# A change to a kernel

A Trainium2 kernel in raw Bass. Each change is traced through the code before it is run; then its result is given, and at the end why.

## The inputs

From the reference program:

~~~python
D_MODEL = 1024
BATCH = 1
SEQ = 256
DEPTH = 2
SSM_GROUP = 16
SSM_GROUPS = 32
SSM_WIDTH = SSM_GROUP * SSM_GROUPS
SSM_STATE = 64
N_HEADS = 8
HEAD_DIM = 64
V_DIM = 2 * HEAD_DIM
QK_WIDTH = N_HEADS * 2 * HEAD_DIM
ATTN_WIDTH = N_HEADS * V_DIM
Q_BLOCK = 128
ROPE_THETA = 10000.0
IN_COLS = SSM_WIDTH + 2 * QK_WIDTH + ATTN_WIDTH + 2 * D_MODEL
SPLITS = [SSM_WIDTH,
          SSM_WIDTH + QK_WIDTH,
          SSM_WIDTH + 2 * QK_WIDTH,
          SSM_WIDTH + 2 * QK_WIDTH + ATTN_WIDTH,
          SSM_WIDTH + 2 * QK_WIDTH + ATTN_WIDTH + D_MODEL]
D_FF = 2816
N_EXPERTS = 8
TOP_K = 2
N_DENSE = (DEPTH + 1) // 2
N_MOE = DEPTH // 2
EPS = 1e-6
SUBLN_EPS = 1e-5
kernel_name = 'hybrid_s5_diffattn_moe_trunk'
~~~

The reference program's inputs, by name, type and shape:

~~~text
x: float32 [1, 256, 1024]
positions: int32 [1, 256]
mix_norm: float32 [2, 1024]
w_in: float32 [2, 1024, 5632]
ssm_lambda_re: float32 [2, 32, 64]
ssm_lambda_im: float32 [2, 32, 64]
ssm_log_dt: float32 [2, 32]
ssm_b_re: float32 [2, 32, 64, 16]
ssm_b_im: float32 [2, 32, 64, 16]
ssm_c_re: float32 [2, 32, 16, 64]
ssm_c_im: float32 [2, 32, 16, 64]
ssm_d: float32 [2, 32, 16]
w_glu: float32 [2, 512, 512]
b_glu: float32 [2, 512]
lambda_q1: float32 [2, 64]
lambda_k1: float32 [2, 64]
lambda_q2: float32 [2, 64]
lambda_k2: float32 [2, 64]
subln: float32 [2, 128]
w_proj_ssm: float32 [2, 512, 1024]
w_proj_attn: float32 [2, 1024, 1024]
w_out: float32 [2, 1024, 1024]
ffn_norm: float32 [2, 1024]
dense_w_gate: float32 [1, 1024, 2816]
dense_w_up: float32 [1, 1024, 2816]
dense_w_down: float32 [1, 2816, 1024]
router_w: float32 [1, 1024, 8]
moe_w_gate: float32 [1, 8, 1024, 2816]
moe_w_up: float32 [1, 8, 1024, 2816]
moe_w_down: float32 [1, 8, 2816, 1024]
final_norm: float32 [1024]
~~~

## The kernel

This version passes the check below. Parts that the changes do not touch are left out, as marked.

~~~python
import math
from contextlib import ExitStack
import numpy as np
import concourse.bass as bass
from concourse import mybir
F32 = mybir.dt.float32
F32R = mybir.dt.float32r
BF16 = mybir.dt.bfloat16
I32 = mybir.dt.int32
U32 = mybir.dt.uint32
ALU = mybir.AluOpType
ACT = mybir.ActivationFunctionType
AX_X = mybir.AxisListType.X
P = 128
SEQ, D, DEPTH = 256, 1024, 2
NT = SEQ // P
KD = D // P
GROUPS, GCH, STATE = 32, 16, 64
PAIRS = GROUPS * STATE // P
SSM_W = GROUPS * GCH
CT = SSM_W // P
LAGS = 4
BLK = SEQ // LAGS
# ... lines 24 to 30 left out
DOUBLINGS = [1 << n for n in range(6)]
# ... lines 32 to 46 left out
PAIR_OF = [0, 1, 0, 1, 0, 1, 0, 0, 0, 3, 0, 3, 0, 3, 1, 0, 3, 1]
# ... lines 48 to 142 left out
def trunk(nc, t):
    ctx = ExitStack()
    with ctx:
        here = [(nc.sbuf_base + 63) // 64 * 64]
        def at(name, shape, dt, addr):
            return nc.alloc_sbuf_tensor_at(name, list(shape), dt, offset=addr)
# ... lines 149 to 153 left out
        def sb(name, shape, dt=F32):
            a = here[0]
            here[0] += size(shape, dt)
            return at(name, shape, dt, a)
# ... lines 158 to 161 left out
        def sem(name):
            return ctx.enter_context(nc.semaphore(name))
        x = sb("x_tok", [P, NT, D])
# ... lines 165 to 167 left out
        raw = sb("w_raw", [P, NRAW, SLOT])
        wh = sb("w_hi", [P, NW, SLOT], F32R)
        wl = sb("w_lo", [P, NW, SLOT], F32R)
        ident = sb("ident", [P, P])
        identb = sb("identb", [P, P], BF16)
        maskb = sb("maskb", [P, P], BF16)
        cosT = sb("rope_cos", [P, NT, 32])
        sinT = sb("rope_sin", [P, NT, 32])
        nsinT = sb("rope_nsin", [P, NT, 32])
        cols = sb("columns", [P, COLUMNS])
# ... lines 178 to 181 left out
        bglu = column("b_glu", DEPTH * CT, l=DEPTH)
        dlag = column("ssm_d", DEPTH * PAIRS, l=DEPTH)
        lre = column("lam_re", DEPTH * PAIRS, l=DEPTH)
        lim = column("lam_im", DEPTH * PAIRS, l=DEPTH)
        ldt = column("log_dt", DEPTH * PAIRS, l=DEPTH)
        nlam = sb("minus_lambda", [P, DEPTH])
        mhalf = sb("minus_half", [P, 4])
        s5m = sb("s5_mag", [P, DEPTH, PAIRS])
        s5c = sb("s5_cos", [P, DEPTH, PAIRS])
        s5s = sb("s5_sin", [P, DEPTH, PAIRS])
# ... lines 192 to 198 stand in the diff
        nb = sb("exp_bias", [P, 4])
        sm = sb("exp_sum", [P, 4])
        rs = sb("exp_rsum", [P, 4])
        c2 = sb("second_map_coef", [P, 2])
        oeps = sb("o_eps", [P, 4])
        oss = sb("o_stat", [P, 2])
        oms = sb("o_mean", [P, 2])
        ors = sb("o_rstd", [P, 2])
        lamP = sb("lambda_powers", [P, 2, LAGS + 1, DEPTH * PAIRS])
        lamC = lamP[:, :, 1:LAGS + 1, :]
        gP = sb("zoh_powers", [P, 2, LAGS, DEPTH * PAIRS])
        w4 = sb("block_turn", [P, 2, DEPTH * PAIRS])
        m4 = sb("block_mag", [P, DEPTH * PAIRS])
        delta = sb("delta16", [P, GCH])
        U4 = sb("uT_lags", [P, PAIRS, BLK])
        a_q, a_k, a_v = room(8192), room(8192), room(8192)
        a_u, a_yh, a_yl = room(4096), room(4096), room(4096)
# ... lines 216 to 223 left out
        grow = at("gain_row", [P, D], F32, a_q + 4096)
        xn = at("x_normed", [P, NT, D], F32, a_v)
        uS = at("uT_by_lag", [P, LAGS, CT, BLK], F32, a_u)
        zT = at("zT_by_lag", [P, LAGS, CT, BLK], F32, a_u)
        ySh = at("yS_hi", [P, CT, SEQ], F32R, a_yh)
        ySl = at("yS_lo", [P, CT, SEQ], F32R, a_yl)
        tab = at("s5_turns", [P, 2, PAIRS, BLK], F32, a_tab)
# ... lines 231 to 234 left out
        Dd = at("s5_d_diag", [P, PAIRS, GCH], F32, a_tab + 30720)
        gs = at("gate_ssm", [P, NT, D], F32, a_tab)
        ga = at("gate_attn", [P, NT, D], F32, a_tab + 8192)
        yBh = at("yB_hi", [P, KD, SEQ], F32R, a_tab + 16384)
        yBl = at("yB_lo", [P, KD, SEQ], F32R, a_tab + 24576)
        RI = at("s5_r", [P, 2, 4 * BLK], F32, a_rr)
        AB = at("s5_products", [P, 2, 2, 4 * BLK], F32, a_rr + 4096)
        SS = at("s5_states", [P, 2, 2, 4 * BLK], F32, a_rr + 8192)
        dec = at("s5_decay", [P, PAIRS, BLK], F32, a_rr + 12288)
        pw1 = at("setup_tmp1", [P, PAIRS, LAGS, GCH], F32, a_rr)
# ... lines 245 to 250 stand in the diff
        ropeA = at("rope_a", [P, 512], F32, a_att)
        ropeB = at("rope_b", [P, 512], F32, a_att + 2048)
        ropeC = at("rope_c", [P, 512], F32, a_att + 4096)
        prob = at("prob", [P, 2, 384], F32, a_att)
        wT = at("attn_wT", [P, 384], F32, a_att + 3072)
        osq = sb("o_square_out", [P, 256])
        osb = at("o_tok", [P, 256], F32, a_att + 4608)
        Braw = at("s5_b_raw", [P, 2, PAIRS, GCH], F32, a_att + 2048)
        act_t = at("act_ff", [P, 2 * SEQ], F32, a_q)
        sg = at("silu_g", [P, 2 * SEQ], F32, a_q + 2048)
        aTh = at("actT_hi", [P, 2, 2, SEQ], F32R, a_u)
        aTl = at("actT_lo", [P, 2, 2, SEQ], F32R, a_yh)
# ... lines 263 to 271 left out
        ysh = at("y_slots_hi", [P, D], F32R, a_yh)
        ysl = at("y_slots_lo", [P, D], F32R, a_yl)
        S = at("select", [P, NT, P], F32, a_att)
# ... lines 275 to 344 left out
        PS = ctx.enter_context(nc.psum_tensor("psum", [P, 8, 512], F32))
        def bank(b):
            return PS[:, b, :]
        s_raw = [sem(f"raw_landed{p}") for p in range(NR)]
        s_hi, s_lo, s_used = sem("w_hi_ready"), sem("w_lo_ready"), sem("w_used")
        s_x0, s_set, s_cols, s_c, s_b = sem("x_landed"), sem("rows_landed"), sem("columns_landed"), sem("c_landed"), sem("b_landed")
        s_lam = sem("lambda_rows_landed")
        s_gf, s_rw, s_out = sem("final_gain_landed"), sem("router_landed"), sem("out_stored")
        s_pool, s_dve, s_actc = sem("pool_step"), sem("dve_step"), sem("act_step")
        s_const = sem("constants_ready")
        s_q1, s_lams, s_lame = sem("decay_angle_ready"), sem("lambda_sums_ready"), sem("lambda_exp_ready")
# ... lines 356 to 362 stand in the diff
        s_acc, s_accA, s_accV = sem("acc_written"), sem("acc_taken_act"), sem("acc_taken_dve")
        s_rope = sem("roped")
        s_bu, s_buf, s_rot = sem("bu_written"), sem("bu_taken"), sem("turned_back")
        s_yc, s_yv = sem("y_products"), sem("y_taken")
        s_gsq, s_gin, s_gth, s_yg, s_ygh, s_ygl = (sem("gelu_square"), sem("gelu_inner"), sem("gelu_tanh_ready"),
                                                   sem("gelu_ready"), sem("yS_hi_ready"), sem("yS_lo_ready"))
        s_sc, s_nb, s_ex, s_w = sem("scores_written"), sem("exp_bias_ready"), sem("exp_ready"), sem("attn_w_ready")
        s_osq, s_ors, s_on = sem("o_squared"), sem("o_rstd_ready"), sem("o_normed")
        s_m = sem("m_ready")
        s_alo = sem("actT_lo_ready")
        s_gu, s_sg, s_act = sem("gate_up_written"), sem("silu_ready"), sem("act_ready")
        s_lg, s_route = sem("exp_second_ready"), sem("routed")
        s_M = sem("choices_ready")
# ... lines 376 to 381 stand in the diff
        GU0 = NJ
        USED0, USED_ROUND = 2 * USED_MIX + USED_FFN, SEG - NB
        def acc_count(l, b, q):
            if b < WO0:
                return 2 * (BLOCK_COUNT * l + b) + q + 1
            return 2 * (BLOCK_COUNT * l + WO0) + NT * q + (b - WO0) + 1
        def used(seg, i, r=None):
            if seg in (0, 2):
                blk, h, n = slot_block(i)
                if blk >= WO0 and h == n - 1:
                    return s_acc, acc_count(seg // 2, blk, NT - 1)
# ... lines 393 to 470 left out
            def do(self, ins):
                ins.then_inc(self.s, 1)
                self.n += 1
            def settle(self):
                if self.r is None:
                    self.eng.wait_ge(self.s, self.n)
                else:
                    self.eng.wait_ge(self.s, self.r * self.per + self.n)
        block = ctx.enter_context(nc.Block())
        @block.sync
        def _(sp):
# ... lines 482 to 493 left out
            def load_gain(n):
                sp.dma_start(grow[:, :], t["gain_rows"][n:n + 1, :].to_broadcast([P, D])).then_inc(s_gr, 16)
# ... lines 496 to 498 left out
            def rows(g, q):
                return slice(64 * g + GCH * q, 64 * g + GCH * (q + 1))
# ... lines 501 to 521 left out
            for seg in range(3):
                for i in range(SEG):
# ... lines 524 to 529 left out
                    if (seg, i) == (1, 5):
                        sp.wait_ge(s_xn, 8)
# ... lines 532 to 549 left out
                e = sp.value_load(eI[0:1, bass.ds(r, 1)], min_val=0, max_val=EXPERTS - 1)
                for i in range(LOADED, SEG):
                    load(3, i, round_src(i, e), r)
                e = sp.value_load(eI[0:1, bass.ds(r + 1, 1)], min_val=0, max_val=EXPERTS - 1)
                for i in range(ahead):
                    load(3, i, round_src(i, e), r, ahead=True)
            with sp.Fori(0, rounds - 1) as r:
                load_round(r, LOADED)
            load_round(rounds - 1, RAHEAD)
            o = t["out"].rearrange("(t p) d -> p t d", p=P)
            for q in range(NT):
# ... lines 561 to 569 stand in the diff
            m = m4[:, ls].rearrange("p (q o) -> p q o", o=1)
# ... lines 571 to 582 stand in the diff
            own.do(V.tensor_tensor(u, src[:, 1], wi, ALU.mult))
            own.do(V.tensor_tensor(w, src[:, 0], wi, ALU.mult))
            own.settle()
            own.do(V.tensor_tensor(T[:, 0], T[:, 0], u, ALU.subtract))
            own.do(V.tensor_tensor(T[:, 1], T[:, 1], w, ALU.add))
            own.settle()
        @block.gpsimd
        def _(pool):
            own = Own(pool, s_pool)
            own.do(nc.gpsimd.memset(ident[:, :], 0.0))
            own.do(nc.gpsimd.memset(maskb[:, :], 0.0))
            own.settle()
            own.do(nc.gpsimd.affine_select(out=ident[:, :], in_=ident[:, :], compare_op=ALU.not_equal, fill=1.0,
# ... lines 596 to 600 left out
            nc.gpsimd.tensor_copy(identb[:, :], ident[:, :]).then_inc(s_const, 1)
            def norm_power(n):
                for q in range(NT):
                    a, b = stat[:, 2 * q:2 * q + 1], stat[:, 2 * q + 1:2 * q + 2]
                    pool.wait_ge(s_ss, 4 * n + 2 * q + (1 if n else 2))
                    own.do(nc.gpsimd.tensor_scalar(mean[:, q:q + 1], a, EPS, None, ALU.add))
                    if n:
                        pool.wait_ge(s_ss, 4 * n + 2 * q + 2)
                        own.settle()
                        own.do(nc.gpsimd.tensor_tensor(mean[:, q:q + 1], mean[:, q:q + 1], b, ALU.add))
                    own.settle()
                    nc.gpsimd.tensor_tensor(rstd[:, q:q + 1], mean[:, q:q + 1], mhalf[:, 0:1], ALU.pow).then_inc(s_rstd, 1)
            norm_power(0)
            for l in range(DEPTH):
# ... lines 615 to 620 stand in the diff
                    if 0 <= s - 17 < HEADS:
                        h = s - 17
                        pool.wait_ge(s_osq, HEADS * l + h + 1)
                        own.do(nc.gpsimd.tensor_tensor(oms[:, :], oss[:, :], oeps[:, 2 * (h % 2):2 * (h % 2) + 2], ALU.add))
                        own.settle()
                        nc.gpsimd.tensor_tensor(ors[:, :], oms[:, :], mhalf[:, 0:2], ALU.pow).then_inc(s_ors, 1)
                norm_power(2 * l + 1)
            own.do(nc.gpsimd.memset(belowf[:, :], 1.0))
            own.do(nc.gpsimd.iota(iotai[:, :], pattern=[[1, P]], base=0, channel_multiplier=0))
            own.settle()
            own.do(nc.gpsimd.memset(ones[:, :], 1.0))
# ... lines 632 to 641 left out
        def _(act):
# ... lines 643 to 646 left out
            act.dma_start(grow[:, :], t["gain_rows"][0:1, :].to_broadcast([P, D])).then_inc(s_gr, 16)
            act.dma_start(rows_[:, 0:4 * DEPTH * HD], t["rows"][:, 0:4 * DEPTH * HD].to_broadcast([P, 4 * DEPTH * HD])).then_inc(s_lam, 16)
            def norm_sum(q, c, ready, dst):
                cs = slice(c * 512, (c + 1) * 512)
                act.wait_ge(*ready)
                nc.scalar.activation(dst[:, cs], x[:, q, cs], ACT.Square, scale=D ** -0.5,
                                     accum_out=stat[:, 2 * q + c:2 * q + c + 1]).then_inc(s_ss, 1)
# ... lines 654 to 656 left out
            for q in range(NT):
                nc.scalar.activation(outsq[q][:, :], x[:, q, :], ACT.Square, scale=D ** -0.5,
                                     accum_out=stat[:, 2 * q:2 * q + 1]).then_inc(s_ss, 2)
            def norm_hi(l, which, groups=range(4)):
                for g in groups:
                    n = TR_AT[l, ("h1", "h2")[which], g]
                    q, kh = g // 2, g % 2
                    act.wait_ge(s_tr, n + 1)
                    nc.scalar.activation(hTh[:, 4 * kh:4 * kh + 4, q * P:(q + 1) * P],
# ... lines 666 to 675 left out
            def setup_taken(l, w, h):
                n = TR_AT[l, w, h]
                act.wait_ge(s_tr, n + 1)
# ... lines 679 to 685 left out
            for l in range(DEPTH):
# ... lines 687 to 695 left out
                for s in range(SEG):
# ... lines 697 to 725 left out
                    if 0 <= s - 18 < HEADS:
                        h = s - 18
                        n = TR_AT[l, "oT", h]
                        act.wait_ge(s_tr, n + 1)
# ... lines 730 to 756 left out
                    if s in (6, 8, 10, 12):
                        b = (s - 4) // 2
                        dst = qT if b < 3 else kT
                        for q in range(NT):
                            n = TR_AT[l, "qkT", 2 * b + q]
                            act.wait_ge(s_tr, n + 1)
# ... lines 763 to 765 left out
                    if 0 <= s - 15 < HEADS:
                        h = s - 15
                        act.wait_ge(s_nb, HEADS * l + h + 1)
                        if h:
                            act.wait_ge(s_tr, TR_AT[l, "wT", h - 1] + 1)
# ... lines 771 to 781 left out
                    if s in (28, 30):
                        for g in (s - 28, s - 27):
                            n = TR_AT[l, "mT", g]
                            act.wait_ge(s_tr, n + 1)
# ... lines 786 to 788 left out
                for q, c in ((0, 0), (0, 1), (1, 0)):
                    norm_sum(q, c, (s_accV, ACCV_L * (l + 1) - 3 + 2 * q + c), outsq[q])
# ... lines 791 to 793 left out
                norm_sum(1, 1, (s_accV, ACCV_L * (l + 1)), outsq[1])
                norm_hi(l, 1, [2, 3])
                if l == 1:
                    act.wait_ge(s_ss, 16)
                    act.dma_start(gfin[:, :], t["final_norm"].rearrange("(o d) -> o d", o=1).to_broadcast([P, D])).then_inc(s_gf, 16)
                if l == 0:
# ... lines 800 to 817 left out
                    for q, c in ((0, 0), (0, 1), (1, 0)):
                        norm_sum(q, c, (s_xf, 2 * q + c + 1), outsq[q])
                    norm_hi(1, 0, [0])
                    norm_sum(1, 1, (s_xf, 4), outsq[1])
# ... lines 822 to 830 left out
            for g in range(2):
                n = TR_AT[1, "hs", g]
                act.wait_ge(s_tr, n + 1)
# ... lines 834 to 836 left out
            with act.Fori(0, rounds) as r:
                def written(name):
                    n = TR0 + ROUND_TR.index(name)
                    act.wait_ge(s_tr, r * R_TR + (n + 1))
# ... lines 841 to 864 left out
                    nc.scalar.activation(ysh[:, c * 512:(c + 1) * 512], bank(c), ACT.Copy).then_inc(s_ysh, 1)
            for q in range(NT):
                for c in range(2):
                    norm_sum(q, c, (s_xf, 4 + 2 * q + c + 1), outsq[2 * q])
        @block.vector
        def _(dve):
            own = Own(dve, s_dve)
            V = nc.vector
            def times_gain(n, q, c, ready=None):
                cs = slice(c * 512, (c + 1) * 512)
                if (q, c) == (0, 0):
# ... lines 876 to 886 stand in the diff
                own.do(V.tensor_copy(posf[:, :], posi[:, :]))
                own.settle()
                for q in range(NT):
                    own.do(V.tensor_scalar(ang[:, q * 32:(q + 1) * 32], invf[:, :], posf[:, q:q + 1], None, ALU.mult))
                dve.wait_ge(s_dt, 1)
                own.do(V.tensor_tensor(ang[:, NA:].rearrange("p (l q) -> p l q", l=DEPTH), lim[:, :, :], dtt[:, :, :], ALU.mult))
                V.tensor_tensor(q1[:, :, :], lre[:, :, :], dtt[:, :, :], ALU.mult).then_inc(s_q1, 1)
                own.settle()
                own.do(V.tensor_scalar(angk[:, :], ang[:, :], 1 / (2 * math.pi), ROUND, ALU.mult, ALU.add))
                own.settle()
                own.do(V.tensor_scalar(angk[:, :], angk[:, :], -ROUND, None, ALU.add))
# ... lines 898 to 917 left out
            def constants():
# ... lines 919 to 962 left out
                    own.do(V.tensor_tensor(o[0], t1, t2, ALU.subtract))
                    own.do(V.tensor_tensor(o[1], t3, t4, ALU.add))
                t1, t2, t3, t4 = (flat(a) for a in (q1, q2, q3, q4))
                lam = [(lr[:, d], li[:, d]) for d in range(LAGS + 1)]
                cmul(lam[2], lam[1], lam[1], t1, t2, t3, t4)
                cmul(lam[3], lam[2], lam[1], t1, t2, t3, t4)
                cmul(lam[4], lam[2], lam[2], t1, t2, t3, t4)
                w2 = (flat(dtt), angk[:, 0:DEPTH * PAIRS])
                c1 = (flat(s5c), flat(s5s))
                cmul(w2, c1, c1, t1, t2, t3, t4)
# ... lines 973 to 979 stand in the diff
                       .rearrange("p (d n) -> p d n", d=LAGS) for d in range(2) for a in (pw1, pw2)]
                cmul((gP[:, 0], gP[:, 1]), (lr[:, 0:LAGS], li[:, 0:LAGS]), (fr, fi), *tmp)
                own.settle()
            def b_powers(l, part):
                if part == 0:
                    dve.wait_ge(s_b, 16 * (l + 1))
                ls = slice(l * PAIRS, (l + 1) * PAIRS)
                full = [P, PAIRS, LAGS, GCH]
                br, bi = (Braw[:, c].rearrange("p q (o n) -> p q o n", o=1).to_broadcast(full) for c in range(2))
                gr, gi = (gP[:, c, :, ls].rearrange("p d (q o) -> p q d o", o=1).to_broadcast(full) for c in range(2))
# ... lines 990 to 1002 left out
            def c_powers(l, part):
                ls = slice(l * PAIRS, (l + 1) * PAIRS)
                if part == 0:
                    dve.wait_ge(s_c, 16 * (l + 1))
                    if l == 0:
                        own.do(V.tensor_reduce(delta[:, :], ident[:, :].rearrange("p (r c) -> p c r", c=GCH), AX_X, ALU.add))
# ... lines 1009 to 1036 left out
            def norm_lo(l, which, g):
                n = TR_AT[l, ("h1", "h2")[which], g]
                q, kh = g // 2, g % 2
                dve.wait_ge(s_thi, thi[0] + g + 1)
                at_ = (slice(None), slice(4 * kh, 4 * kh + 4), slice(q * P, (q + 1) * P))
                V.tensor_tensor(hTl[at_], bank(4 + n % 2).rearrange("p (k n) -> p k n", n=P), hTh[at_].bitcast(F32),
                                ALU.subtract).then_inc(s_trf[n % 2], 1)
            def rope(l, b, q):
                blk = BLOCK_COUNT * l + b
                dve.wait_ge(s_acc, 2 * blk + q + 1)
                if b > 1 and q == 0:
                    dve.wait_ge(s_tr, TR_AT[l, "qkT", 2 * (b - 1) + 1] + 1)
# ... lines 1049 to 1052 left out
                cs, sn, ns = cosT[:, q, :], sinT[:, q, :], nsinT[:, q, :]
                bc3 = lambda a: a.rearrange("p (g f) -> p g f", g=1).to_broadcast([P, 8, 32])
                own.do(V.tensor_tensor(Av[:, :, 0, :], src[:, :, 0, :], bc3(cs), ALU.mult))
                own.do(V.tensor_tensor(Av[:, :, 1, :], src[:, :, 1, :], bc3(cs), ALU.mult))
                own.do(V.tensor_tensor(Bv[:, :, 0, :], src[:, :, 1, :], bc3(ns), ALU.mult))
                V.tensor_tensor(Bv[:, :, 1, :], src[:, :, 0, :], bc3(sn), ALU.mult).then_inc(s_accV, 1)
                accv[0] += 1
                dve.wait_ge(s_accV, accv[0])
                own.settle()
                V.tensor_tensor(A[:, :], A[:, :], ropeB[:, :], ALU.add).then_inc(s_rope, 1)
                rp[0] += 1
# ... lines 1064 to 1069 stand in the diff
                bu = bank(6).rearrange("p (c n) -> p c n", c=2)
                A, B = AB[:, 0], AB[:, 1]
                own.do(V.tensor_tensor(A, bu, turn[0], ALU.mult))
                V.tensor_tensor(B, bu, turn[1], ALU.mult).then_inc(s_buf, 1)
                dve.wait_ge(s_buf, QUADS * l + b + 1)
                own.settle()
                own.do(V.tensor_tensor(RI[:, 0], A[:, 0], B[:, 1], ALU.add))
                own.do(V.tensor_tensor(RI[:, 1], A[:, 1], B[:, 0], ALU.subtract))
                own.settle()
                d = dec[:, cs, :].rearrange("p q k -> p (q k)")
                for c in range(2):
# ... lines 1081 to 1093 left out
            def out_block(l, b, tiles=range(NT)):
                pair, cs = PAIR_OF[b], slice(block_column(b), block_column(b) + 512)
                for q in tiles:
                    dve.wait_ge(s_acc, acc_count(l, b, q))
                    src = bank(2 * pair + q)
                    if b < WO0:
                        g_ = gs if b < PA0 else ga
                        i = V.scalar_tensor_tensor(g_[:, q, cs], g_[:, q, cs], 1.0, src, ALU.add, ALU.mult)
                    else:
                        i = V.tensor_tensor(x[:, q, cs], x[:, q, cs], src, ALU.add)
                    i.then_inc(s_accV, 1)
                    accv[0] += 1
            def turns(ns):
                for n in ns:
                    double_turns(own, n)
# ... lines 1109 to 1111 left out
            for q in range(NT):
                times_gain(0, q, 0)
                times_gain(0, q, 1)
                row_scale(0, q)
            dve_split(dve, 0, 0)
            for l in range(DEPTH):
# ... lines 1118 to 1126 left out
                for s in range(SEG):
                    kt = GELU_AT.get(s)
                    yb = bank(7)[:, (kt % 2) * 256:(kt % 2 + 1) * 256] if kt is not None else None
                    if 0 <= s - 17 < HEADS:
                        h = s - 17
                        n = TR_AT[l, "o", h]
                        dve.wait_ge(s_tr, n + 1)
                        if h:
                            dve.wait_ge(s_tr, TR_AT[l, "oT", h - 1] + 1)
                        V.tensor_copy(osb[:, :], bank(4 + n % 2)[:, 0:256]).then_inc(s_trf[n % 2], 1)
                    if 0 <= s - 16 < HEADS:
# ... lines 1138 to 1145 left out
                        for q in range(NT):
                            sl = slice(q * P, q * P + (q + 1) * P)
# ... lines 1148 to 1161 left out
                    if 0 <= s - 16 < HEADS:
                        h = s - 16
                        n = TR_AT[l, "wT", h]
                        dve.wait_ge(s_tr, n + 1)
                        if h:
                            dve.wait_ge(s_tr, TR_AT[l, "o", h - 1] + 1)
# ... lines 1168 to 1186 left out
                    if s == Z_LANDED_AT:
                        dve.wait_ge(s_ygh, 2 * l + 1)
                        V.scalar_tensor_tensor(by_block(ySl), by_lag(zT), 0.5, by_block(ySh).bitcast(F32),
                                               ALU.mult, ALU.subtract).then_inc(s_ygl, 1)
                    if l == 0 and s < 5:
                        split_ahead(dve_split, dve, seg, s)
                    if l == 0 and s == 0:
                        constants()
                    if l == 0 and s == 1:
                        b_powers(0, 0)
                    if l == 0 and s == 2:
# ... lines 1198 to 1208 stand in the diff
                        rope(l, (s - 2) // 2, 0)
                    if s in (5, 7, 9, 11):
                        rope(l, (s - 3) // 2, 1)
                    if s == 23:
                        dve.wait_ge(s_ygh, 2 * (l + 1))
                        V.scalar_tensor_tensor(by_block(ySl), by_lag(zT), 0.25, by_block(ySh).bitcast(F32), ALU.mult,
                                               ALU.subtract).then_inc(s_ygl, 1)
                    if s in (28, 30):
                        for g in (s - 28, s - 27):
                            n = TR_AT[l, "mT", g]
                            thi[0] += 1
# ... lines 1220 to 1224 left out
                    if s in (27, 29):
                        cs = slice(0, 512) if s == 27 else slice(512, 1024)
                        dve.wait_ge(s_accV, accv[0])
                        for q in range(NT):
                            i = V.tensor_tensor(gs[:, q, cs], gs[:, q, cs], ga[:, q, cs], ALU.add)
                        i.then_inc(s_m, 1)
                    if s < SEG - 1 and (l or s >= 5):
                        split_ahead(dve_split, dve, seg, s)
                    if s == 21:
                        dve.wait_ge(s_accA, ACCA_L * l + 2 * sum(1 for k in range(GLU + 1) if k in EVAC_BY_ACT))
                        V.scalar_tensor_tensor(by_lag(zT), by_block(glt), 1.0, by_lag(zT), ALU.add, ALU.mult).then_inc(s_yg, 1)
                def summed(q, c):
                    out_block(l, WO0 + c, [q])
                    return s_accV, accv[0]
# ... lines 1239 to 1247 stand in the diff
                row_scale(n, 1)
                for g in (2, 3):
                    norm_lo(l, 1, g)
                thi[0] += 4
                if l == 0:
                    split_ahead(dve_split, dve, seg, SEG - 1)
                    for j in range(NJ):
                        if j < NJ - 1:
                            split_ahead(dve_split, dve, 1, FFN_AT["g", j + 1] - AHEAD)
                            split_ahead(dve_split, dve, 1, FFN_AT["u", j + 1] - AHEAD)
# ... lines 1258 to 1270 left out
                        if 4 <= j < 10:
                            turns(DOUBLINGS[j - 4:j - 3])
# ... lines 1273 to 1283 left out
                        return s_xf, 2 * q + c + 1
                    for c in range(2):
                        times_gain(2, 0, c, dense_sum(0, c))
                    half = dense_sum(1, 0)
                    row_scale(2, 0)
                    times_gain(2, 1, 0, half)
                    times_gain(2, 1, 1, dense_sum(1, 1))
                    norm_lo(1, 0, 0)
                    row_scale(2, 1)
                    for g in (1, 2, 3):
                        norm_lo(1, 0, g)
# ... lines 1295 to 1302 stand in the diff
                for q in range(NT):
                    i = V.tensor_scalar(S[:, q, :], iota128[:, :], pcol[:, q:q + 1], None, ALU.is_equal)
                    if q:
                        i.then_inc(s_S, 1)
                    else:
                        own.do(i)
            n = TR_AT[1, "logitsT", 0]
            dve.wait_ge(s_tr, n + 1)
            V.tensor_copy(lgT[0:EXPERTS, :], bank(4 + n % 2)[0:EXPERTS, 0:SEQ]).then_inc(s_trf[n % 2], 1)
            n = TR_AT[1, "logits", 0]
            dve.wait_ge(s_tr, n + 1)
# ... lines 1314 to 1344 left out
            dve.wait_ge(s_tr, n + 1)
# ... lines 1346 to 1402 left out
            def scattered(r, last=False):
                for k, (q, c, b) in enumerate(SCATTERS):
# ... lines 1405 to 1407 left out
                    if last:
# ... lines 1409 to 1411 left out
                        cs = slice(c * 512, (c + 1) * 512)
                        V.tensor_tensor(outt[:, q, cs], x[:, q, cs], gfin[:, cs], ALU.mult).then_inc(s_of, 1)
# ... lines 1414 to 1416 left out
            with dve.Fori(0, rounds) as r:
# ... lines 1418 to 1429 left out
                for i in range(SEG):
                    if i == 3:
                        scattered(r)
                        for q in range(NT):
                            n = TR0 + ROUND_TR.index(f"ST{q}")
                            dve.wait_ge(s_tr, r * R_TR + (n + 1))
# ... lines 1436 to 1452 left out
                    if i in LAST_UP[:5] or i == 28:
                        j = LAST_UP.index(i) if i in LAST_UP else 5
                        n = block_width(j)
                        dve.wait_ge(s_sg, r * NB + (GU0 + j + 1))
                        if j == 5:
                            dve.wait_ge(s_tr, r * R_TR + (TR0 + ROUND_TR.index("act4") + 1))
                        V.tensor_tensor(moe_act[:, 0:n], moe_sg[:, 0:n], bank(3 + 4 * (j % 2))[:, 0:n], ALU.mult).then_inc(s_act, 1)
                for c in range(2):
                    dve.wait_ge(s_ysh, r * 2 + (c + 1))
                    V.tensor_tensor(ysl[:, c * 512:(c + 1) * 512], bank(c), ysh[:, c * 512:(c + 1) * 512].bitcast(F32),
                                    ALU.subtract).then_inc(s_ysl, 1)
            assert own.n - base == own.per
# ... lines 1465 to 1471 stand in the diff
            mm = nc.tensor.matmul
            def mm3(out, lh, ll, rh, rl, start, stop):
                mm(out, lh, rh, start=start, stop=False)
                mm(out, ll, rh, start=False, stop=False)
                return mm(out, lh, rl, start=False, stop=stop)
            def tr_bank(n):
                if n >= 2:
                    pe.wait_ge(*freed(n - 2))
                return bank(4 + n % 2)
            def tr_bank_r(r, name):
                n = TR0 + ROUND_TR.index(name)
                pe.wait_ge(*freed(n - 2, r))
                return bank(4 + n % 2)
            def transposes(dst, srcs):
                for k, s in enumerate(srcs):
                    i = nc.tensor.transpose(dst[:, k * P:(k + 1) * P], s, ident[:, :])
                i.then_inc(s_tr, 1)
            def idle_products(n, b=7):
                for _ in range(n):
                    mm(bank(b)[:, 0:P], identb[:, :], maskb[:, :], start=True, stop=True)
            def to_T(l, name, n, groups=range(4)):
                for g in groups:
# ... lines 1494 to 1504 stand in the diff
                if w == "tT":
                    pe.wait_ge(s_e, l + 1)
                halves = [slice(64 * g, 64 * g + 64) for g in range(2)]
                if w == "bT":
                    for k in range(8):
                        for r in halves:
                            i = mm(b[r, k * STATE:(k + 1) * STATE],
                                   Bl[l][r, h // 2, 8 * (h % 2) + k, :, :].rearrange("p d n -> p (d n)"), ident[r, r],
                                   start=(k == 0), stop=(k == 7))
                else:
                    for p in range(PAIRS):
                        for c, E in enumerate((Ere, Ein)):
                            for r in halves:
                                mm(b[r, p * GCH:(p + 1) * GCH], Bl[l][r, c, p, :, :].rearrange("p d n -> p (d n)"), E[r, p, 0, :],
                                   start=(p == 0 and c == 0), stop=False)
                    for r in halves:
                        i = mm(b[r, 0:PAIRS * GCH], ident[r, r], Dd[r, :, :].rearrange("p q n -> p (q n)"), start=False, stop=True)
                i.then_inc(s_tr, 1)
            def between(l, todo):
                for what, h in todo:
                    if what == "scores":
# ... lines 1526 to 1530 left out
                        for q in (1, 0):
                            for c in range(2):
                                n, off = (q + 1) * P, (1 - q) * 256
                                mm(bank(2 + c)[:, off:off + n], qT[c * 64:(c + 1) * 64, h, q * P:(q + 1) * P],
                                   kT[c * 64:(c + 1) * 64, h, 0:n], start=(q == 1), stop=False)
                        for c in range(2):
                            for q in (1, 0):
                                n, off = (q + 1) * P, (1 - q) * 256
                                i = mm(bank(2 + c)[:, off + q * P:off + n], identb[:, :], maskb[:, :],
# ... lines 1540 to 1545 left out
                    elif what == "o":
# ... lines 1547 to 1551 left out
                        mm(b[:, 0:P], wT[:, 0:P], vh[0], start=True, stop=False)
                        mm(b[:, P:2 * P], wT[:, P:2 * P], vh[0], start=False, stop=False)
                        mm(b[:, P:2 * P], wT[:, 2 * P:3 * P], vh[1], start=False, stop=True).then_inc(s_tr, 1)
# ... lines 1555 to 1566 left out
                    elif what == "bu":
# ... lines 1568 to 1573 left out
                        for k in range(4):
                            p = 4 * h + k
                            for c in range(2):
                                for g in range(2):
                                    r = slice(64 * g, 64 * g + 64)
                                    i = mm(bank(6)[r, c * 256 + k * BLK:c * 256 + (k + 1) * BLK], Bt[r, c, p, :], U4[r, p, :],
                                           start=(k == 0 and c == 0), stop=(k == 3 and c == 1))
                        i.then_inc(s_bu, 1)
                    elif what == "y":
# ... lines 1583 to 1588 left out
                        for k in range(4):
                            p = 4 * h + k
                            S = SS[:, h % 2, :, k * BLK:(k + 1) * BLK]
                            for g in range(2):
                                r = slice(64 * g, 64 * g + 64)
                                o = bank(7)[r, y0 + k * BLK:y0 + (k + 1) * BLK]
                                mm(o, Tm[r, p, :, :].rearrange("p j n -> p (j n)"), U4[r, p, :], start=(k == 0), stop=False)
                                mm(o[:, 1:BLK], Ere[r, p, 1:LAGS + 1, :].rearrange("p d n -> p (d n)"), S[r, 0, 0:BLK - 1], start=False, stop=False)
                                i = mm(o[:, 1:BLK], Ein[r, p, 1:LAGS + 1, :].rearrange("p d n -> p (d n)"), S[r, 1, 0:BLK - 1], start=False, stop=(k == 3))
# ... lines 1598 to 1609 left out
            for l in range(DEPTH):
# ... lines 1611 to 1613 left out
                else:
                    idle_products(4)
                    to_T(l, "h1", 2, [0, 1])
                    idle_products(20)
                    to_T(l, "h1", 2, [2, 3])
                    idle_products(16)
                for s in range(SEG - 2):
# ... lines 1621 to 1642 left out
                    if blk in (U_BLOCK, GLU):
                        ah, al = (hTh, hTl) if blk == U_BLOCK else (ySh, ySl)
                        for c in range(CT):
# ... lines 1646 to 1650 left out
                            for kk in range(4):
                                k = 4 * h + kk
                                cs = slice(c * P, (c + 1) * P)
                                i = mm3(o, H[:, kk, cs], L[:, kk, cs], ah[:, k, :], al[:, k, :],
# ... lines 1655 to 1659 left out
                    else:
                        ah, al = ((ySh, ySl) if blk in (PS0, PS0 + 1) else (yBh, yBl) if blk in (PA0, PA0 + 1)
                                  else (hTh, hTl))
                        for q in range(NT):
# ... lines 1664 to 1668 left out
                            for kk in range(4):
                                k = 4 * h + kk
                                tk = slice(q * P, (q + 1) * P)
# ... lines 1672 to 1678 left out
                pe.wait_ge(*freed(TR_AT[l, "mT", 3]))
                for q in range(NT):
                    for s in (SEG - 2, SEG - 1):
                        blk, h, _ = slot_block(s)
                        if (q, s) == (1, SEG - 1):
                            to_T(l, "h2", 2 * l + 1, [0, 1])
                        pe.wait_ge(s_lo, nslot(seg, s) + 1)
                        H, L = parts(seg, s, 4)
                        for kk in range(4):
                            k = 4 * h + kk
                            tk = slice(q * P, (q + 1) * P)
# ... lines 1690 to 1696 stand in the diff
                    pe.wait_ge(*freed(TR_AT[l, "h2", 3]))
                if l == 0:
                    def gate_up2(j):
                        for n, what in enumerate("gu"):
                            i_ = FFN_AT[what, j]
                            if j:
                                pe.wait_ge(s_act, j)
                            pe.wait_ge(s_lo, nslot(1, i_) + 1)
                            H, L = parts(1, i_, KD)
                            for c in range(2):
                                cs = slice(c * P, (c + 1) * P)
                                for k in range(KD):
                                    if (j, n, c, k % 4) == (0, 0, 0, 0):
                                        pe.wait_ge(*freed(TR_AT[0, "h2", 2 + k // 4]))
                                    i = mm3(bank(gate_bank(j) + n)[:, c * SEQ:(c + 1) * SEQ], H[:, k, cs], L[:, k, cs],
# ... lines 1712 to 1741 left out
            i.then_inc(s_tr, 1)
            b = tr_bank(TR_AT[1, "logits", 0])
            pe.wait_ge(*freed(TR_AT[1, "logitsT", 0]))
            for q in range(NT):
                i = nc.tensor.transpose(b[:, q * 8:(q + 1) * 8], lgT[0:EXPERTS, q * P:(q + 1) * P],
                                        ident[0:EXPERTS, 0:EXPERTS])
            i.then_inc(s_tr, 1)
            b = tr_bank(TR_AT[1, "places", 0])
            idle_products(28)
            pe.wait_ge(s_M, 1)
            mm(b[:, 0:8], below[:, :], Mb[:, 0, :], start=True, stop=False)
            mm(b[:, 8:16], onesb[:, :], Mb[:, 0, :], start=False, stop=False)
            mm(b[:, 8:16], below[:, :], Mb[:, 1, :], start=False, stop=False)
            mm(b[:, 16:24], onesb[:, :], Mb[:, 0, :], start=False, stop=False)
            mm(b[:, 16:24], onesb[:, :], Mb[:, 1, :], start=False, stop=True).then_inc(s_tr, 1)
            def gather(b, g):
                for kk in range(4):
                    k = 4 * g + kk
                    for q in range(NT):
                        i = mm(b[:, kk * P:(kk + 1) * P], xn[:, q, k * P:(k + 1) * P], S[:, q, :],
                               start=(kk == 0 and q == 0), stop=(kk == 3 and q == 1))
# ... lines 1763 to 1769 stand in the diff
            pe.wait_ge(*freed(TR_AT[1, "hs", 1]))
            pe.wait_ge(s_route, 1)
            rounds = pe.value_load(rI[0:1, 0:1], min_val=EXPERTS, max_val=MAX_ROUNDS)
            def scatter(r):
                pe.wait_ge(s_ysl, r * 2 + 2)
                for q, c, b in SCATTERS:
                    tk, cs = slice(q * P, (q + 1) * P), slice(c * 512, (c + 1) * 512)
                    mm(bank(b), ST[:, tk], ysh[:, cs], start=True, stop=False)
                    mm(bank(b), ST[:, tk], ysl[:, cs], start=False, stop=True).then_inc(s_scat, 1)
            with pe.Fori(0, rounds) as r:
# ... lines 1780 to 1836 left out
            idle_products(32, b=3)
# ... lines 1838 to 1910 left out
~~~

## The check

Each version is built for the chip and then run in the instruction-level simulator with its race detector on. The run must end, and the outputs must be finite and agree with the reference within bounds. A version can fail by a data race, a semaphore race, a deadlock, NaN or inf, wrong values, a read of memory that it has not written, or a refusal by the build. The simulator fills memory that was never written with NaN and refuses most reads of bytes that still belong to an earlier tile. The race detector takes semaphore waits and drains, with what follows from them, as order. Queue order serves between TensorE's matmuls and transposes, except in the row-tile case below; on another engine it does not order a compute instruction's write after an earlier compute instruction's read, whatever the distance. It also counts as data races, when nothing orders them, two engines on one PSUM bank and 32-partition quadrant, reads included; two matmuls from different row tiles of one tiling mode into one bank and quadrant; and two Pool instructions in which different Q7 cores both read or both write the same 16 partitions, the cores being counted from each operand's start partition. A wait on an engine's compute instruction covers its earlier compute instructions. Most reads of SBUF or PSUM bytes last written under another tensor's name are refused, padding included.

## Change 1, to the kernel above

~~~diff
--- before.py
+++ after.py
@@ -192,7 +192,6 @@
         s5fr = sb("s5_fr", [P, DEPTH, PAIRS])
         s5fi = sb("s5_fi", [P, DEPTH, PAIRS])
         stat = sb("norm_stat", [P, 4])
-        rowscale = sb("row_scale", [P, NT, P])
         mean = sb("norm_mean", [P, 4])
         rstd = sb("norm_rstd", [P, 4])
         mx = sb("score_max", [P, 4])
@@ -245,6 +244,7 @@
         pw2 = at("setup_tmp2", [P, PAIRS, LAGS, GCH], F32, a_rr + 4096)
         TS = at("s5_direct_lags", [P, PAIRS, GCH], F32, a_rr + 8192)
         Bl = [at(f"s5_b_powers{l}", [P, 2, PAIRS, LAGS, GCH], F32, (a_q, a_k)[l]) for l in range(DEPTH)]
+        ABp = at("first_turn_products", [P, 2, 2, BLK * 4], F32, a_yh)
         gel = at("gelu_tmp", [P, QUADS, 4 * BLK], F32, a_yl)
         gth = at("gelu_tanh", [P, QUADS, 4 * BLK], F32, a_yh)
         glt = at("glu_tanh", [P, CT, SEQ], F32, a_rr)
@@ -356,7 +356,7 @@
         s_ang, s_trig, s_dt = sem("angles_ready"), sem("trig_ready"), sem("dt_ready")
         s_bl, s_e, s_tmz, s_tm = sem("b_powers_ready"), sem("c_powers_ready"), sem("direct_zeroed"), sem("direct_landed")
         s_u4, s_zt = sem("u_lags_landed"), sem("z_landed")
-        s_of, s_ss, s_rstd, s_rs, s_xn, s_xs = sem("out_times_gain"), sem("norm_sum"), sem("norm_rstd_ready"), sem("row_scale_ready"), sem("x_times_gain_ready"), sem("x_normed_ready")
+        s_of, s_ss, s_rstd, s_xn = sem("out_times_gain"), sem("norm_sum"), sem("norm_rstd_ready"), sem("x_normed_ready")
         s_gr, s_xf, s_ft = sem("gain_row_landed"), sem("x_summed"), sem("dense_down_written")
         s_tr, s_thi = sem("tr_written"), sem("tr_hi_taken")
         s_trf = [sem("tr_free_even"), sem("tr_free_odd")]
@@ -376,6 +376,7 @@
         s_rwh, s_rwl = sem("router_w_hi_ready"), sem("router_w_lo_ready")
         s_S, s_ysh, s_ysl, s_scat, s_scatv = sem("select_ready"), sem("y_hi_ready"), sem("y_lo_ready"), sem("scattered"), sem("scatter_taken")
         s_fin = sem("out_ready")
+        s_w4, s_turn = sem("block_turn_ready"), sem("turns_ready")
         R_TR = len(ROUND_TR)
         TR0 = len(TR)
         USED_MIX, USED_FFN = 15, 2 * NJ - 1
@@ -561,9 +562,8 @@
                 sp.wait_ge(s_fin, q + 1)
                 sp.dma_start(o[:, q, :], outt[:, q, :]).then_inc(s_out, 16)
             sp.wait_ge(s_out, 16 * NT)
-        def start_turns(own, l):
+        def start_turns(own, l, V=nc.vector):
             ls = slice(l * PAIRS, (l + 1) * PAIRS)
-            V = nc.vector
             own.do(V.memset(tab[:, 0, :, 0:1], 1.0))
             own.do(V.memset(tab[:, 1, :, 0:1], 0.0))
             own.do(V.tensor_copy(tab[:, :, :, 1], w4[:, :, ls]))
@@ -571,12 +571,12 @@
             own.do(V.tensor_copy(dec[:, :, :], m.to_broadcast([P, PAIRS, BLK])))
             own.settle()
             own.do(V.memset(dec[:, :, 0:1], 0.0))
-        def double_turns(own, n):
-            V = nc.vector
+        def double_turns(own, n, V=nc.vector, scratch=None):
+            scratch = scratch or AB
             k = min(n, BLK - 1 - n)
             T, src = tab[:, :, :, n + 1:n + 1 + k], tab[:, :, :, 1:k + 1]
-            u = AB[:, 0].rearrange("p a n -> p (a n)")[:, 0:PAIRS * k].rearrange("p (q k) -> p q k", q=PAIRS)
-            w = AB[:, 1].rearrange("p a n -> p (a n)")[:, 0:PAIRS * k].rearrange("p (q k) -> p q k", q=PAIRS)
+            u = scratch[:, 0].rearrange("p a n -> p (a n)")[:, 0:PAIRS * k].rearrange("p (q k) -> p q k", q=PAIRS)
+            w = scratch[:, 1].rearrange("p a n -> p (a n)")[:, 0:PAIRS * k].rearrange("p (q k) -> p q k", q=PAIRS)
             wr, wi = (tab[:, c, :, n:n + 1].to_broadcast([P, PAIRS, k]) for c in range(2))
             own.do(V.tensor_tensor(T[:, 0], src[:, 0], wr, ALU.mult))
             own.do(V.tensor_tensor(T[:, 1], src[:, 1], wr, ALU.mult))
@@ -615,6 +615,13 @@
                 if l == 1:
                     pool.wait_ge(s_xn, 8)
                 nc.gpsimd.memset(Tm[:, :, :, :], 0.0).then_inc(s_tmz, 1)
+                if l == 0:
+                    pool.wait_ge(s_w4, 1)
+                    start_turns(own, 0, nc.gpsimd)
+                    own.settle()
+                    for k in DOUBLINGS:
+                        double_turns(own, k, nc.gpsimd, ABp)
+                    nc.gpsimd.memset(dec[:, :, 0:1], 0.0).then_inc(s_turn, 1)
                 if l == 1:
                     norm_power(2)
                 for s in range(SEG):
@@ -876,11 +883,13 @@
                     dve.wait_ge(s_gr, 16 * (n + 1))
                 if ready:
                     dve.wait_ge(*ready)
-                V.tensor_tensor(xn[:, q, cs], x[:, q, cs], grow[:, cs], ALU.mult).then_inc(s_xn, 1)
-            def row_scale(n, q, matrix=True):
+                own.do(V.tensor_tensor(xn[:, q, cs], x[:, q, cs], grow[:, cs], ALU.mult))
+            def row_scale(n, q):
                 dve.wait_ge(s_rstd, NT * n + q + 1)
-                if matrix:
-                    V.tensor_scalar(rowscale[:, q, :], ident[:, :], rstd[:, q:q + 1], None, ALU.mult).then_inc(s_rs, 1)
+                own.settle()
+                for c in range(2):
+                    cs = slice(c * 512, (c + 1) * 512)
+                    V.tensor_scalar(xn[:, q, cs], xn[:, q, cs], rstd[:, q:q + 1], None, ALU.mult).then_inc(s_xn, 1)
             def angles():
                 dve.wait_ge(s_set, 32)
                 NA = NT * 32
@@ -973,7 +982,7 @@
                 cmul((w4[:, 0], w4[:, 1]), w2, w2, t1, t2, t3, t4)
                 own.do(V.tensor_tensor(m4[:, :], flat(s5m), flat(s5m), ALU.mult))
                 own.settle()
-                own.do(V.tensor_tensor(m4[:, :], m4[:, :], m4[:, :], ALU.mult))
+                V.tensor_tensor(m4[:, :], m4[:, :], m4[:, :], ALU.mult).then_inc(s_w4, 1)
                 fr, fi = (flat(a).rearrange("p (o n) -> p o n", o=1).to_broadcast([P, LAGS, DEPTH * PAIRS])
                           for a in (s5fr, s5fi))
                 tmp = [a[:, 8 * d:8 * d + 8].rearrange("p q d n -> p (q d n)")[:, 0:LAGS * DEPTH * PAIRS]
@@ -1064,6 +1073,8 @@
                 dve.wait_ge(s_rope, rp[0])
             accv, rp = [0], [0]
             def states(l, b):
+                if (l, b) == (0, 0):
+                    dve.wait_ge(s_turn, 1)
                 dve.wait_ge(s_bu, QUADS * l + b + 1)
                 cs = slice(4 * b, 4 * b + 4)
                 turn = [tab[:, c, cs, :].rearrange("p (o q) k -> p o (q k)", o=1).to_broadcast([P, 2, 4 * BLK]) for c in range(2)]
@@ -1198,11 +1209,6 @@
                         b_powers(0, 1)
                     if l == 0 and s in (2, 3):
                         c_powers(0, s - 2)
-                    if l == 0 and s in (3, 4):
-                        if s == 3:
-                            start_turns(own, 0)
-                            own.settle()
-                        turns(DOUBLINGS[(0, 4)[s - 3]:(4, 6)[s - 3]])
                     if s in STATES_AT:
                         states(l, STATES_AT[s])
                     if s in (4, 6, 8, 10):
@@ -1239,9 +1245,8 @@
                 n = 2 * l + 1
                 for c in range(2):
                     times_gain(n, 0, c, summed(0, c))
-                half = summed(1, 0)
                 row_scale(n, 0)
-                times_gain(n, 1, 0, half)
+                times_gain(n, 1, 0, summed(1, 0))
                 for g in (0, 1):
                     norm_lo(l, 1, g)
                 times_gain(n, 1, 1, summed(1, 1))
@@ -1295,8 +1300,6 @@
                     thi[0] += 4
             dve.wait_ge(s_rwh, 1)
             V.tensor_tensor(rwl[:, :, :], rw[:, :, :], rwh[:, :, :].bitcast(F32), ALU.subtract).then_inc(s_rwl, 1)
-            for q in range(NT):
-                V.tensor_scalar(xn[:, q, :], xn[:, q, :], rstd[:, q:q + 1], None, ALU.mult).then_inc(s_xs, 1)
             dve_split(dve, 3, 0, PROLOGUE)
             def select():
                 own.settle()
@@ -1465,7 +1468,7 @@
             scattered(rounds, last=True)
             for q in range(NT):
                 dve.wait_ge(s_of, 2 * q + 2)
-                row_scale(4, q, matrix=False)
+                dve.wait_ge(s_rstd, NT * 4 + q + 1)
                 V.tensor_scalar(outt[:, q, :], outt[:, q, :], rstd[:, q:q + 1], None, ALU.mult).then_inc(s_fin, 1)
         @block.tensor
         def _(pe):
@@ -1494,11 +1497,7 @@
                     q, kh = g // 2, g % 2
                     b = tr_bank(TR_AT[l, name, g])
                     pe.wait_ge(s_xn, 4 * n + g + 1)
-                    pe.wait_ge(s_rs, NT * n + q + 1)
-                    for k in range(4):
-                        i = mm(b[:, k * P:(k + 1) * P], xn[:, q, (4 * kh + k) * P:(4 * kh + k + 1) * P], rowscale[:, q, :],
-                               start=(k == 0), stop=(k == 3))
-                    i.then_inc(s_tr, 1)
+                    transposes(b, [xn[:, q, k * P:(k + 1) * P] for k in range(4 * kh, 4 * kh + 4)])
             def setup(l, w, h):
                 b = tr_bank(TR_AT[l, w, h])
                 pe.wait_ge(s_bl, 2 * l + (h // 2 + 1 if w == "bT" else 2))
@@ -1690,7 +1689,7 @@
                             i = mm3(bank(2 * PAIR_OF[blk] + q), hTh[:, k, tk], hTl[:, k, tk], H[:, kk, :], L[:, kk, :],
                                     start=False, stop=(kk == 3))
                         i.then_inc(s_acc, 1)
-                idle_products(44)
+                idle_products(48)
                 to_T(l, "h2", 2 * l + 1, [2, 3])
                 idle_products(16)
                 if l:
@@ -1763,7 +1762,6 @@
                 i.then_inc(s_tr, 1)
             idle_products(12)
             pe.wait_ge(s_S, 1)
-            pe.wait_ge(s_xs, NT)
             for g in range(2):
                 gather(tr_bank(TR_AT[1, "hs", g]), g)
             idle_products(20)
~~~

### Trace

**Step 1. The hunks.**
- `rowscale` goes, 1024 bytes per partition less. `ABp` is placed at `a_yh`.
- `s_rs`, `s_xs` go; `s_w4`, `s_turn` come, so the count is level.
- `start_turns` and `double_turns` gain an engine argument, and `double_turns` a scratch argument too.
- Pool builds `tab` and `dec` for l=0 after `s_w4`.
- `times_gain` counts on `s_dve`. `row_scale` scales `xn` in place and now increments `s_xn`.
- The last `m4` square increments `s_w4`. `states(0,0)` waits `s_turn`. DVE's building at s = 3, 4 goes.
- The h2 tail is reordered; the later scaling of `xn` and the `s_xs` wait go.
- The final norm waits `s_rstd` directly.
- `to_T` transposes `xn`; idle products go from 44 to 48.

**Step 2. Size of the scratch.** `ABp` is `[P, 2, 2, 256]` F32, 4096 bytes, against `room(4096)`. For n=32, k = min(32, 31) = 31, so `PAIRS*k` = 496 of the 512 elements in `scratch[:, 0]`. For n=1, it is 16. It fits.

**Step 3. Is ABp's memory free then?** Printed users of `a_yh` are `ySh`, `gth`, `aTl` and `ysh`. All come after y products, which need SS from `states`, which waits `s_turn` first. Their writes are therefore after Pool's last access. If `outsq` lies there, Pool has waited `s_ss` 2 and 4 in `norm_power(0)`, which covers both Squares. Each u and w is written under the name `ABp` before it is read. The left-out placements may hold another early user; the printed lines show none.

**Step 4. Pool's inputs.** DVE's order is the `w4` cmul, the first `m4` square, `own.settle()`, then the second square `.then_inc(s_w4, 1)`. Pool's `pool.wait_ge(s_w4, 1)` covers that one and earlier DVE work, hence `w4` too. The square no longer counts on `s_dve`. Does `start_turns(own, 1)` on DVE still see it finished? It comes far later, after many waits on later DVE increments, which cover it.

**Step 5. Pool's own chain.** Memset columns 0, copy column 1, copy `dec`, settle, memset `dec` column 0, settle. Doubling n=1 reads column 1 and writes column 2; n=2 writes 3 and 4; n=32 writes 33 to 63. In each, the four products touch distinct places, then settle, the subtract and add, then settle. The repeated `dec` memset follows a settle and raises `s_turn`. All operands start at partition 0, so each Q7 core keeps to its own 16 partitions. Operands are SBUF F32 with mult, add and subtract, none of it PSUM; the Trainium skill's GPSIMD page bars only PSUM here.

**Step 6. Do tab or dec overlap live setup buffers?** `tab` takes 8192 bytes from `a_tab`. The printed neighbour `Dd` is at +30720. `dec` takes `a_rr+12288` to +16384. `pw1` ends at +4096, `pw2` at +8192, `TS` at +9216 and `SS` at +12288, so DVE may still use `pw1` and `pw2` while Pool works. `AB` itself spans `pw2`, and Pool does not use it. Lines 231 to 234 are not shown.

**Step 7. The removed DVE block held settles.** Its settles stood between the last uses of `pw2` in `c_powers(0, 1)` and the first write of `AB` in `states`. Does anything else order them? `rope` at s = 4 and 5 does `own.settle()` after later increments, which covers those reads if the first states come after. `STATES_AT` is left out. `states` waits `s_bu`, whose products need U lags landed and the bT blocks, so it is late. No printed line shows a gap.

**Step 8. s_xn counting.** Per norm, `row_scale` adds 2 for q=0 and 2 for q=1, total 4. PE waits `4 * n + g + 1`: n=0 waits 1, 2, 3, 4; n=3 waits 13 to 16. Increment c=0 covers columns 0 to 511, the k 0 to 3 of kh=0. Pool and SP waits of 8 still mean norm 1 finished, and now imply the gain reads ended, since `row_scale` settled first.

**Step 9. In-place scaling.** `own.settle()` follows both `times_gain` for that q, so the read after write is ordered. For q=1 at norm 1, `times_gain(n, 1, 0, summed(1, 0))` and (1,1) precede `row_scale(n, 1)`. PE reads q=0 while DVE writes q=1, which is disjoint. The rewrite for the next norm follows results that depended on the transposes.

**Step 10. Deadlock in the h2 tail.** DVE does q=0 sums, then `row_scale(n, 0)` waiting `s_rstd` 2n+1. Pool needs `s_ss` 4n+1 and 4n+2. ACT makes these from (0,0) and (0,1), before (1,0). Neither needs `summed(1, 0)`. DVE then sums (1,0), whose `s_acc` PE raised before its `to_T` [0, 1]. ACT's (1,0) sum then runs, and `norm_lo` 0 and 1 follow. PE goes on to (1, SEG-1), DVE sums (1,1), and Pool gives the second rstd. No cycle.

**Step 11. Norm 2.** `row_scale(2, 0)` comes after `dense_sum(1, 0)`, then PE takes g=0 on `s_xn` 9. ACT `norm_hi(1, 0, [0])` frees the way to `norm_sum(1, 1)`, which waits `s_xf` 4, raised before `norm_lo(1, 0, 0)`. `row_scale(2, 1)` follows. It runs through. `s_w4` comes from `constants()`, which in its printed lines needs nothing Pool does later.

**Step 12. MoE gather.** It formerly needed `xn` scaled after the transposes. Now norm 3 leaves `xn` scaled once, and the second scaling is gone. PE has already waited `s_xn` 16 in `to_T`, in its own queue, before `gather`. Values are scaled exactly once.

**Step 13. The transposes and the end.** `transposes` writes four fp32 128-column blocks to one bank after `tr_bank`'s wait, and raises `s_tr` once as before. With 48 idle products bank 7 is only touched as before. The final norm waits `s_rstd` 8+q+1, as the removed call did.

**Step 14. Weighing.** No printed line breaks. The riskiest new access is Pool's write of `tab`, `dec` and `ABp` beside DVE's setup; it is closed by `pool.wait_ge(s_w4, 1)` in front and `dve.wait_ge(s_turn, 1)` behind. What remains is an unseen alias of `a_yh` or the place of the first states, which would be a race. The forecast is a pass.

Verdict before the run: it passes the check (chance of passing: 82 in 100).

### Result

The version failed with a data race.

~~~text
PsumBankConflict: PSUM bank conflict (core 0): PE WRITE(psum) and the earlier DVE READ(psum) both use PSUM bank 7, partitions 0-31, and nothing orders them: the earlier instruction is DVE instruction #362 and engine PE is only synchronized with DVE instructions through #361.
Prior Instruction I-3266 : DVE TensorTensor wait:S[acc_written]>=35 out=[dt.float32@x_tok_49_set+1024:[[2048, 128], [1, 512]]] in=[dt.float32@x_tok_49_set+1024:[[2048, 128], [1, 512]], dt.float32@psum_set+3584:[[4096, 128], [1, 512]]] op=AluOpType.add  update:S[acc_taken_dve]++1
Current Instruction I-5969 :  PE Matmult out=[dt.float32@psum_set+3584:[[4096, 128], [1, 128]]] in=[dt.bfloat16@maskb_57_set:[[128, 128], [1, 128]], dt.bfloat16@identb_56_set:[[128, 128], [1, 128]]] start_tensor_calc=True stop_tensor_calc=True tile_size=(128, 128) tile_position=(0, 0) 
~~~

## Trying a fix

The message has PE writing bank 7 for an idle product (`identb`, `maskb`) after DVE #362 read it; PE knows DVE only through #361. `acc_written` 35 is `acc_count(0, WO0, 1)` = 32 + 2 + 1, so #362 is the add in `summed(1, 0)`, reading bank 2*3+1 = 7. Formerly that add preceded `row_scale(n, 0)`, whose `s_rs` increment PE awaited in `to_T` for groups 0 and 1. The change moved `row_scale(n, 0)` before it, so `s_xn` 4n+2 stops at #361. The products in `SEG - 1` use bank 3, then `idle_products(48)` writes bank 7 unordered. PE must wait for this add. ACT's own wait gives its count, `ACCV_L * (l + 1) - 1`; placed before the idle products, it keeps the new DVE order. Layer 1 shares the line.

~~~diff
--- before.py
+++ after.py
@@ -1690,4 +1690,5 @@
                                     start=False, stop=(kk == 3))
                         i.then_inc(s_acc, 1)
+                pe.wait_ge(s_accV, ACCV_L * (l + 1) - 1)
                 idle_products(48)
                 to_T(l, "h2", 2 * l + 1, [2, 3])
~~~

The wait covers the bank 7 read in both layers. It cannot close a cycle: DVE's add needs `s_acc` 35 or its layer 1 counterpart, raised earlier by PE, and the preceding `row_scale(n, 0)` needs only ACT and Pool work on q=0. The later add at q=1, c=1 reads bank 3. Norm 2 keeps `dense_sum(1, 0)` before its `row_scale`. The remaining risk is a later fault hidden by this stop, in layer 1 or the rounds; a pass is likely. Chance of passing: 85 in 100.

The patched version passed the check.

The pass bears out that the unordered read of bank 7 was the fault, and no later one shows in the simulator; the patched version was not run on a chip. The patch cures it, adding just the missing wait. It keeps all of the change and gives up only the overlap of the idle products with that add. Restoring `half = summed(1, 0)` before `row_scale(n, 0)` would serve too, at the price of the new order.

## Why change 1 failed

The check decides the case: two engines on one PSUM bank and quadrant need an order, reads included. Before the change, one wait of PE in `to_T` covered this read indirectly, because DVE had summed before it scaled.

On a chip the hazard is real: the Trainium skill's PSUM page says such an overlap raises `PSUM_COLLISION` and spoils data, and an early dummy write would destroy the unread sum. Twelve 512-column matmuls and eight transposes stand between, so an actual overlap may be rare.

The trace in hindsight. Step 13 went wrong: "With 48 idle products bank 7 is only touched as before." It looked at who writes the bank, but not at who still reads it or which wait had ordered that read. Step 10 had the needed facts: it notes that `row_scale(n, 0)` does not need `summed(1, 0)`, and that the `s_acc` count for that sum is raised before `to_T`. It used them only to rule out a deadlock.

The value of `WO0` stands in left-out lines, but `WO0` and `WO0 + 1` fit the last two of the 18 entries of `PAIR_OF`, and the message's count of 35 and its bank agree. With that, `PAIR_OF`, `out_block`, the default `b=7` and the diff's new order give the bank and the missing wait. Step 14's "No printed line breaks" is therefore false too. It ranked Pool's new buffers as the riskiest place; the message names none of them, and the patched version passes with them unchanged.

To carry over. When a change moves a PSUM read or write past the instruction whose increment another engine awaits, list that engine's next accesses to the same bank and 32-partition quadrant, dummy matmuls included. Name the wait that now orders them.
